# A change to a kernel

A Trainium2 kernel in Tile. Each change is traced through the code before it is run; then its result is given, and at the end why.

## The inputs

From the reference program:

~~~python
D_MODEL = 1024
BATCH = 1
SEQ = 256
DEPTH = 1
CHUNK = 64
EPS = 1e-6
LRU_WIDTH = D_MODEL
LRU_HEADS = 8
LRU_HEAD_DIM = LRU_WIDTH // LRU_HEADS
LRU_CONV = 4
LRU_C = 8.0
CONV_WIDTH = D_MODEL
CONV_GROUPS = 8
CONV_K = 3
N_BRANCHES = 2
IN_COLS = 2 * LRU_WIDTH + 3 * CONV_WIDTH + N_BRANCHES * D_MODEL
PEER_HEADS = 8
PEER_NKEYS = 128
PEER_N = PEER_NKEYS * PEER_NKEYS
PEER_DKEY = 256
PEER_HALF = PEER_DKEY // 2
PEER_TOPK = 16
PEER_BLOCK = 128
DEPTH_2 = 2
N_MIXERS = 4
ROPE_THETA = 500000.0
Q_BLOCK = 128
LN_EPS = 1e-5
RMS_EPS = 1e-6
MAX_POS_OFFSET = 4096
DIFF_HEADS = 8
DIFF_HEAD_DIM = 64
FOX_HEADS = 16
FOX_HEAD_DIM = 64
MLA_HEADS = 16
MLA_NOPE = 64
MLA_ROPE = 32
MLA_V = 64
MLA_Q_RANK = 384
MLA_KV_RANK = 256
MOBA_HEADS = 16
MOBA_HEAD_DIM = 64
MOBA_BLOCK = 256
MOBA_TOPK = 3
MOBA_Q_CHUNK = 32
PARTIAL_ROT = 64 // 4
D_FF = 2816
CONV_WIDTH_2 = 3
DEEPNORM_ALPHA = (2 * DEPTH_2) ** 0.25
DEEPNORM_BETA = (8 * DEPTH_2) ** -0.25
_drawn_inputs = setup_inputs
def setup_inputs(seed=0):
    out = dict(first_inputs(seed))
    for name, value in second_inputs(seed + 1).items():
        if name != "x":
            out[name + "_2"] = value
    return out
def setup_inputs(seed=0):
    import zlib
    import numpy as np
    out = dict(_drawn_inputs(seed))
    spreads = {}
    factors = {'b_a': 37.703,
     'b_x': 25.341,
     'diff_lambda_q2_2': 8.0,
     'diff_lambda_k2_2': 8.0,
     'diff_subln_g_2': 86.277,
     'ffn_conv_b_2': 8.0,
     'diff_lambda_q1_2': 64.0,
     'diff_lambda_k1_2': 8.0}
    for name, (base, spread) in spreads.items():
        noise = np.random.default_rng([zlib.crc32(name.encode()), seed]).standard_normal(out[name].shape)
        drawn = base * np.exp(spread * noise) if base else spread * noise
        out[name] = __import__('jax').numpy.asarray(drawn.astype(out[name].dtype))
    for name, factor in factors.items():
        out[name] = (out[name] * factor).astype(out[name].dtype)
    return out
~~~

## The kernel

This version passes the check below. Parts that the changes do not touch are left out, as marked.

~~~python
import math
from contextlib import ExitStack, contextmanager
import numpy as np
import concourse.bass as bass
import concourse.tile as tile
from concourse import mybir
from concourse._compat import with_exitstack
F32 = mybir.dt.float32
F32R = mybir.dt.float32r
F16 = mybir.dt.float16
BF = mybir.dt.bfloat16
I32 = mybir.dt.int32
U32 = mybir.dt.uint32
AF = mybir.ActivationFunctionType
OP = mybir.AluOpType
AX = mybir.AxisListType
PSUM = bass.MemoryType.PSUM
T = 256
D = 1024
KC = D // 128
DFF = 2816
NF = DFF // 128
ALPHA = 4.0 ** 0.25
# ... lines 24 to 27 left out
NW = 3
X1 = 1
# ... lines 30 to 37 stand in the diff
_PAR = [
    ("norm1_g", 8), ("conv_a_w", 32), ("conv_a_b", 8), ("b_a", 8), ("b_x", 8), ("lam", 8),
    ("conv_b_w", 24), ("norm2_g", 8), ("final_g", 8), ("ln1_g", 16), ("ln1_b", 16),
    ("ln2_g", 16), ("ln2_b", 16), ("fconv_w", 2 * 3 * NF), ("fconv_b", 2 * NF), ("subln", 1),
    ("b_f", 1), ("invf", 1), ("sgn", 1),
]
_OFF = {}
_n = 0
for _k, _w in _PAR:
    _OFF[_k] = _n
# ... lines 48 to 76 left out
):
    nc = tc.nc
    pe, dve, act, pool = nc.tensor, nc.vector, nc.scalar, nc.gpsimd
    cp = ctx.enter_context(tc.tile_pool(name="cp", bufs=1))
    wp = ctx.enter_context(tc.tile_pool(name="wp", bufs=NW))
    sm = ctx.enter_context(tc.tile_pool(name="sm", bufs=2))
    pacc = ctx.enter_context(tc.tile_pool(name="pacc", bufs=1, space=PSUM))
    pw = ctx.enter_context(tc.tile_pool(name="pw", bufs=4, space=PSUM))
    dram = ctx.enter_context(tc.tile_pool(name="dram", bufs=1, space=bass.MemoryType.DRAM))
# ... lines 86 to 132 left out
        ph = st["phase"]
# ... lines 134 to 168 left out
    def weight(key):
        i = st["use"]
        assert order[i][0] == key, (order[i][0], key)
        st["use"] += 1
        w_split(i + NW + st["extra"])
        return splits.pop(i)
    def mm3(o, w, x, start, stop):
        pe.matmul(o, w[0], x[0], start=start, stop=False, skip_group_check=True)
        pe.matmul(o, w[1], x[0], start=False, stop=False, skip_group_check=True)
# ... lines 178 to 213 stand in the diff
        o = _OFF[name] + j
# ... lines 215 to 221 stand in the diff
    sp8 = cp.tile([128, 8], F32, name="sp8")
    tri = cp.tile([128, 128], F32, name="tri")
    one1 = cp.tile([128, 1], F32, name="one1")
    rC = cp.tile([128, T], F32, name="rC")
# ... lines 226 to 245 stand in the diff
    def pump(n):
        bgs["acc"] += n
        while bgs["acc"] >= 1.0:
            bgs["acc"] -= 1.0
# ... lines 250 to 252 left out
    def split2(hi, lo, src):
        act.activation(hi, src, AF.Copy)
        dve.tensor_tensor(lo, src, hi.bitcast(F32), op=OP.subtract)
    def series_log1p(dst, z, shape, pool_, name):
# ... lines 257 to 263 left out
        for k in range(7, 0, -1):
            dve.scalar_tensor_tensor(dst, dst, 1.0 / (2 * k + 1), s2, op0=OP.add, op1=OP.mult)
# ... lines 266 to 271 stand in the diff
    sks = []
    for tag, n, b in (("eb", 4, 2), ("ph", 2, 3), ("pl", 2, 3)):
        for j in range(2):
            t = gp.tile([128, n, 128], F32, tag=tag, name=f"sk{tag}{j}", bufs=b)
            sks += [(t, q, len(sks)) for q in range(n)]
    with tc.tile_pool(name="b1", bufs=1) as b1, tc.tile_pool(name="w1", bufs=X1) as w1:
        w_phase(0, w1, X1)
        def full(name, dt=F32, tag=None):
            return b1.tile([128, KC, T], dt, name=name, tag=tag or name)
# ... lines 281 to 287 left out
        jp = b1.tile([128, 128], I32, name="jp")
        pool.iota(jp, pattern=[[1, 128]], base=0, channel_multiplier=-1)
# ... lines 290 to 296 stand in the diff
        xgh, xgl = full("xgh", F32R, "nh"), full("xgl", F32R, "nl")
        def scaled(c):
# ... lines 299 to 317 stand in the diff
            for j in range(1, ntaps):
                dve.scalar_tensor_tensor(y[:, j:], src[:, :T - j], P_(wname, (ntaps - 1 - j) * 8 + c), y[:, j:],
                                         op0=OP.mult, op1=OP.add)
        XG = 3
        pss = {}
        def xa_proj(c):
# ... lines 324 to 337 stand in the diff
            if c >= XG:
                xa_proj(c)
            ps = pss.pop(c)
# ... lines 341 to 343 left out
            act.activation(xnh[:, c, :], xn, AF.Copy, scale=P_("norm1_g", c))
            dve.scalar_tensor_tensor(xnl[:, c, :], xn, P_("norm1_g", c), xnh[:, c, :].bitcast(F32),
                                     op0=OP.mult, op1=OP.subtract)
# ... lines 347 to 359 stand in the diff
                act.activation(xch[:, c, :], xc[:, c, :], AF.Copy)
                dve.tensor_tensor(xcl[:, c, :], xc[:, c, :], xch[:, c, :].bitcast(F32), op=OP.subtract)
        lamc = PAR[:, _OFF["lam"]:_OFF["lam"] + 8]
# ... lines 363 to 367 left out
        act.activation(zz, ab, AF.Exp, scale=-1.0)
# ... lines 369 to 397 left out
            ls = b1.tile([128, 2], F32, name="ls")
# ... lines 399 to 405 left out
        yb = full("yb")
# ... lines 407 to 424 left out
        ss, rd = full("ss", tag="xch"), full("rd", tag="xcl")
        lru = full("lru")
# ... lines 427 to 458 left out
        for c in range(8):
            W = weight(("in", 40 + c))
# ... lines 461 to 467 left out
        mh, ml = full("mh", F32R, "nh"), full("ml", F32R, "xa")
        acc = new_acc("wo")
        for c in range(8):
            W = weight(("in", 48 + c))
            ps = bank([128, T], f"mb{c}")
# ... lines 473 to 502 stand in the diff
        iE = gp.tile([128, 128, TI], F16, name="iE", bufs=1)
        i1T = gp.tile([128, T], F16, name="i1T", bufs=1)
        i2T = gp.tile([128, T], F16, name="i2T", bufs=1)
# ... lines 506 to 547 left out
        def topk():
# ... lines 549 to 565 left out
            for tt in range(2):
# ... lines 567 to 617 left out
                tp = bank([128, 3, 128], f"tk{tt}")
                for j in range(3):
                    pe.transpose(tp[:, j, :], src3[:, j, :], ident)
                ts = slice(tt * 128, tt * 128 + 128)
# ... lines 622 to 626 left out
        for c in range(17):
            if c < 16:
                W = weight(("q", c))
                ps = bank([128, T], f"q{c}")
# ... lines 631 to 637 stand in the diff
                k = c // 2 - 1
                t = gp.tile([128, T], F32, tag="al", name=f"x2t{k}")
                pool.tensor_tensor(t, hgh[:, k, :].bitcast(F32), hgl[:, k, :].bitcast(F32), op=OP.add)
# ... lines 641 to 699 left out
        acc = new_acc("pv")
        def gated(i):
            o = (i % 32) * T
            ph = gp.tile([128, T], F32R, tag="ph", name=f"ph{i}", bufs=3)
            pl = gp.tile([128, T], F32R, tag="pl", name=f"pl{i}", bufs=3)
            split2(ph, pl, Hs[i // 32][:, o:o + T])
            return ph, pl
# ... lines 707 to 891 stand in the diff
                    v_step(tag, pv, k, xh, xl)
                if n >= 2:
                    scores(n - 2)
                if n >= 3:
                    tp(n - 3)
            for k in range(VS[tag][7], 8):
                v_step(tag, pv, k, xh, xl)
                if k == VS[tag][7]:
                    scores(6)
                    tp(5)
                if k == min(VS[tag][7] + 1, 7):
                    scores(7)
            V = v_done(tag, pv, rows)
            acc = new_acc(tag + "wo")
            tp(6)
            pv_(0, V)
            pv_(1, V)
            pv_(2, V)
            tail, prev = [], None
            for m in range(8):
# ... lines 912 to 927 stand in the diff
        def qk_scores(q, kzj, cterm=None):
            sc = []
            for c in range(2):
                s = bank([128, 384], "s")
                for tt in range(2):
                    n = (tt + 1) * 128
                    o = s[:, 0:128] if tt == 0 else s[:, 128:384]
                    pe.matmul(o, q[:, tt * 128:tt * 128 + 128], kzj[:, c, 0:n], start=True, stop=False,
                              skip_group_check=True)
# ... lines 937 to 941 left out
        def softmax_exp(sc, name, cq=None):
# ... lines 943 to 953 left out
            Z = bp.tile([128, 2, 2], F32, tag="Z", name=name + "Z", bufs=2)
# ... lines 955 to 962 left out
        def transposed(a, name):
            tp = bank([128, 3, 128], name + "tp")
            for j in range(3):
                pe.transpose(tp[:, j, :], a[:, j * 128:(j + 1) * 128], ident)
            aT = bp.tile([128, 3, 128], F32, tag="aT", name=name + "aT", bufs=16)
# ... lines 968 to 970 left out
        rSb = rS.unsqueeze(1).to_broadcast([128, 2, T])
        swap = [(i + 8) % 16 if i < 16 else i for i in range(32)]
        qr, scs, ats, os_, rzs = {}, {}, {}, {}, {}
        def d_proj(n, ps):
            qs = bp.tile([128, 2, T], F32, tag="qs", name=f"qs{n}", bufs=1)
            q2 = bp.tile([128, 2, T], F32, tag="q2", name=f"q2{n}", bufs=3)
            sh = bp.tile([128, 2, T], F32, tag="sh", name=f"sh{n}", bufs=1)
# ... lines 978 to 995 stand in the diff
            w = bp.tile([128, 2], F32, tag="nlz", name=f"nlz{m}", bufs=2)
            dve.scalar_tensor_tensor(w, rz[:, 1, :], nlam, Z[:, 0, :], op0=OP.mult, op1=OP.mult)
# ... lines 998 to 1006 left out
        def d_pv(m, V):
            aT = ats.pop(m)
# ... lines 1009 to 1019 left out
                sq = bp.tile([128, T], F32, tag="sq", name=f"oq{m}{tt}", bufs=3)
# ... lines 1021 to 1026 left out
        def d_ot(m):
# ... lines 1028 to 1033 left out
            ov = op_.rearrange("p a b -> p (a b)")
            act.activation(oh, ov, AF.Copy, scale=g8)
# ... lines 1036 to 1042 stand in the diff
        pf = bp.tile([128, 1], F32, name="pf")
        dve.tensor_copy(pf, pidx)
# ... lines 1045 to 1048 left out
        C3 = bp.tile([128, T], BF, name="C3")
# ... lines 1050 to 1075 stand in the diff
            z2 = bp.tile([128, 2, 16], F32, name="fz2")
            fe = bp.tile([128, 2, 16], F32, name="fe")
            lg = bp.tile([128, 2, 16], F32, name="lg")
            act.activation(z2, zt, AF.Copy)
            dve.scalar_tensor_tensor(fe, z2, -1.0, z2, op0=OP.mult, op1=OP.max)
            act.activation(fe, fe, AF.Exp, scale=-1.0)
            series_log1p(lg, fe, [128, 2, 16], bp, "fl")
            dve.scalar_tensor_tensor(lg, z2, 0.0, lg, op0=OP.min, op1=OP.subtract)
            cps = bank([16, T], "fcs")
            pe.matmul(cps[:, 0:128], lg[:, 0, :], tri, start=True, stop=True, skip_group_check=True)
            pe.matmul(cps[:, 128:256], lg[:, 0, :], one1.to_broadcast([128, 128]), start=False, stop=False,
                      skip_group_check=True)
            pe.matmul(cps[:, 128:256], lg[:, 1, :], tri, start=False, stop=True, skip_group_check=True)
            cT = bp.tile([16, T], F32, name="cT")
            c1 = bp.tile([16, T], F32, name="fc1")
            c2t = bp.tile([16, T], BF, name="c2t")
            act.activation(cT, cps, AF.Copy)
            dve.tensor_copy(C3[0:16, :], cT)
            dve.tensor_tensor(c1, cT, C3[0:16, :], op=OP.subtract)
            dve.tensor_copy(c2t, c1)
            dve.tensor_copy(C3[32:48, :], c1)
            dve.tensor_tensor(c1, c1, c2t, op=OP.subtract)
            dve.tensor_copy(C3[64:80, :], c1)
            cqp = bank([128, 2, 16], "cqp")
# ... lines 1100 to 1122 stand in the diff
            sc = qk_scores(qr.pop(m), kz[m % 3], cterm)
            scs[m], rzs[m], _ = softmax_exp(sc, f"f{m}", cq[:, 2 * m:2 * m + 2, :])
        def f_tp(m):
            p = scs.pop(m)
            ats[m] = [transposed(p[:, c, :], f"f{m}{c}") for c in range(2)]
        def f_pv(m, V):
# ... lines 1129 to 1140 left out
        def f_ot(m):
            oS = os_.pop(m)
            op_ = bank([128, 2, 128], f"ft{m}")
            for tt in range(2):
                pe.transpose(op_[:, tt, :], oS[:, tt].rearrange("p a b -> p (a b)"), ident)
            oh = bp.tile([128, T], F32R, tag="oh", name=f"foh{m}", bufs=3)
# ... lines 1147 to 1155 stand in the diff
    def cols(v):
# ... lines 1157 to 1207 left out
def kernel(**inputs):
# ... lines 1209 to 1212 left out
    args = [nc.dram_tensor(f"in_{k}_dram", a.shape, mybir.dt.from_np(a.dtype), kind="ExternalInput").ap()
            for k, a in arrays.items()]
    args.append(nc.dram_tensor("out_0_dram", (128, KC, T), F32, kind="ExternalOutput").ap())
# ... lines 1216 to 1220 left out
~~~

## The check

Each version is built for the chip and then run in the instruction-level simulator with its race detector on. The run must end, and the outputs must be finite and agree with the reference within bounds. A version can fail by a data race, a semaphore race, a deadlock, NaN or inf, wrong values, a read of memory that it has not written, or a refusal by the build. The simulator fills memory that was never written with NaN and refuses most reads of bytes that still belong to an earlier tile. Tile gives a tile its slot at its first write; tiles of one tag take their slots in the order in which the code first writes them, while other ready work may be reordered; a deadlock over slots is found when the kernel is built.

## Change 1, to the kernel above

~~~diff
--- before.py
+++ after.py
@@ -30,8 +30,6 @@
 PK = 1.6
 PG = 1.6
 X3 = 3
-AL = 3
-FL = 2
 VS = {"d": (0, 0, 1, 2, 3, 4, 4, 5), "f": (0, 0, 2, 3, 4, 5, 6, 7)}
 NEG = -1.0e30
 LAM_INIT = 0.8 - 0.6 * math.exp(-0.3 * 0)
@@ -178,36 +176,27 @@
         pe.matmul(o, w[0], x[1], start=False, stop=stop, skip_group_check=True)
     def bank(shape, name, dt=F32):
         return pw.tile(shape, dt, tag="w", name=name)
-    def proj(o, W, xh, xl, wide=False):
+    def proj(o, W, xh, xl):
         for k in range(KC):
             s = slice(k * 128, (k + 1) * 128)
-            x_ = (xh[k][:, 0:T + 2], xl[k][:, 0:T + 2]) if wide else (xh[:, k, :], xl[:, k, :])
-            mm3(o, (W[0][:, s], W[1][:, s]), x_, k == 0, k == KC - 1)
-    def proj_group(outs, Ws, xh, xl, per_bank=1):
-        for k in range(KC):
-            s = slice(k * 128, (k + 1) * 128)
-            for j, (o, W) in enumerate(zip(outs, Ws)):
-                mm3(o, (W[0][:, s], W[1][:, s]), (xh[:, k, :], xl[:, k, :]), k == 0 and j % per_bank == 0,
-                    k == KC - 1)
+            mm3(o, (W[0][:, s], W[1][:, s]), (xh[:, k, :], xl[:, k, :]), k == 0, k == KC - 1)
     def new_acc(name):
-        return [pacc.tile([128, 2, T], F32, tag=f"acc{j}", name=f"{name}{j}") for j in range(4)]
-    def add_k(acc, W, ph, pl, first, last):
-        for d in range(8):
-            s = slice(d * 128, (d + 1) * 128)
-            mm3(acc[d // 2][:, d % 2, :], (W[0][:, s], W[1][:, s]), (ph, pl), first and d % 2 == 0, last)
-    def finish(acc, Wa, pa, Wb, pb, after):
-        def part(W, p, d, last):
-            s = slice(d * 128, (d + 1) * 128)
-            mm3(acc[d // 2][:, d % 2, :], (W[0][:, s], W[1][:, s]), p, False, last)
-        for d in range(4):
-            part(Wa, pa, d, False)
-        for j in range(4):
-            part(Wb, pb, 2 * j, True)
-            part(Wb, pb, 2 * j + 1, True)
-            if j < 2:
-                part(Wa, pa, 2 * j + 4, False)
-                part(Wa, pa, 2 * j + 5, False)
-            after(j)
+        return [pacc.tile([128, 512], F32, tag=f"acc{j}", name=f"{name}{j}") for j in range(4)]
+    def add_part(acc, W, p, tt, halves, first, last):
+        ts = slice(tt * 128, tt * 128 + 128)
+        for x_, w_, f, l in ((p[0], W[0], first, False), (p[1], W[0], False, False), (p[0], W[1], False, last)):
+            for nh in halves:
+                pe.matmul(acc[2 * tt + nh], x_[:, ts], w_[:, nh * 512:nh * 512 + 512], start=f, stop=l,
+                          skip_group_check=True)
+    def add_k(acc, W, p, first, last):
+        for tt in range(2):
+            add_part(acc, W, p, tt, (0, 1), first, last)
+    def finish(acc, tail, after):
+        for tt, halves in ((0, (0, 1)), (1, (0,)), (1, (1,))):
+            for j, (W, p) in enumerate(tail):
+                add_part(acc, W, p, tt, halves, False, j == len(tail) - 1)
+            for nh in halves:
+                after(tt, nh)
     xt0 = cp.tile([128, NPAR], F32, name="par_sb")
     PAR = xt0
     def P_(name, j=0, p=128):
@@ -215,7 +204,6 @@
         return PAR[:p, o:o + 1]
     ident = cp.tile([128, 128], F32, name="ident")
     identb = cp.tile([128, 128], BF, name="identb")
-    ones = cp.tile([128, 128], F32, name="ones")
     maskb = cp.tile([128, 128], BF, name="maskb")
     nhalf = cp.tile([128, 2], F32, name="nhalf")
     sp4 = cp.tile([128, 8], F32, name="sp4")
@@ -226,20 +214,24 @@
     rS = cp.tile([128, T], F32, name="rS")
     nlam = cp.tile([128, 1], F32, name="nlam")
     g8 = cp.tile([128, 1], F32, name="g8")
-    def stats_add(ps, sq, c):
-        for tt in range(2):
-            pe.matmul(ps[:, tt, :], sq[:, tt * 128:(tt + 1) * 128], ones, start=(c == 0 and tt == 0),
-                      stop=(c == KC - 1), skip_group_check=True)
-    def rstd_bcast(ps, eps, name, rb=None, keep=None):
+    def rstd(ss, eps, name, keep=None):
         m = sm.tile([128, 2], F32, tag="ms", name=name + "m")
-        dve.tensor_scalar(m, ps[:, :, 0], eps, None, op0=OP.add)
+        dve.tensor_tensor(m, ss[:, :, 0], ss[:, :, 1], op=OP.add)
+        dve.tensor_scalar(m, m, 1.0 / D, eps, op0=OP.mult, op1=OP.add)
         r = (keep or sm).tile([128, 2], F32, tag="rs", name=name + "r")
         pool.tensor_tensor(r, m, nhalf, op=OP.pow)
-        rb = bank([128, T], name + "b") if rb is None else rb
+        return r
+    def bcast(r, rb):
         for tt in range(2):
             pe.matmul(rb[:, tt * 128:(tt + 1) * 128], r[:, tt:tt + 1].to_broadcast([128, 128]), ident,
                       start=tt == 0, stop=True, skip_group_check=True)
-        return rb, r
+        return rb
+    def turn(tp, src, tt, chunks):
+        for c in chunks:
+            pe.transpose(tp[c // 2][:, c % 2, tt * 128:tt * 128 + 128], src[:, tt, c * 128:c * 128 + 128], ident)
+    def turn_banks(name):
+        return [pacc.tile([128, 2, T], F32, tag=f"acc{j}", name=f"{name}{j}") if j < 2 else
+                bank([128, 2, T], f"{name}{j}") for j in range(4)]
     bgs = {"gen": None, "acc": 0.0}
     def background(gen):
         bgs["gen"], bgs["acc"] = gen, 0.0
@@ -266,6 +258,11 @@
         dve.tensor_scalar(dst, dst, 1.0, 2.0, op0=OP.add, op1=OP.mult)
         dve.tensor_tensor(dst, dst, s, op=OP.mult)
     hdram = dram.tile([128, 8 * T], F32, name="hdram")
+    h3dram = dram.tile([128, 8 * T], F32, name="h3dram")
+    rows = dram.tile([72, 128], F32, name="rows")
+    def row_bcast(t, name, li=0):
+        j = (_OFF[name] - _OFF["final_g"]) // 8 + li
+        nc.sync.dma_start(t, rows[8 * j:8 * j + 8, :].rearrange("a b -> (a b)").partition_broadcast(128))
     pctx = ExitStack()
     xp = ctx.enter_context(tc.tile_pool(name="xp", bufs=1))
     gp = pctx.enter_context(tc.tile_pool(name="gp", bufs=2))
@@ -290,7 +287,6 @@
         dve.tensor_scalar(ident, jp, 0.0, None, op0=OP.is_equal)
         dve.tensor_scalar(identb, jp, 0.0, None, op0=OP.is_equal)
         dve.tensor_scalar(maskb, jp, 0.0, NEG, op0=OP.is_gt, op1=OP.mult)
-        dve.memset(ones, 1.0 / D)
         dve.memset(nhalf, -0.5)
         dve.tensor_scalar(tri, jp, 0.0, None, op0=OP.is_ge)
         dve.memset(one1, 1.0)
@@ -299,19 +295,29 @@
             act.activation(xgh[:, c, :], x[:, c, :], AF.Copy, scale=P_("norm1_g", c))
             dve.scalar_tensor_tensor(xgl[:, c, :], x[:, c, :], P_("norm1_g", c), xgh[:, c, :].bitcast(F32),
                                      op0=OP.mult, op1=OP.subtract)
-        sqp = pacc.tile([128, 2, 128], F32, tag="acc0", name="n1s")
-        sqs = full("sqs", tag="yb")
-        def square(c):
-            act.activation(sqs[:, c, :], x[:, c, :], AF.Square)
-        for c in range(2):
-            square(c)
+        xps = [pacc.tile([128, 4, 128], F32, tag=f"acc{j}", name=f"xps{j}") for j in range(4)]
+        junk = full("junk", tag="yb").rearrange("p a b -> p (a b)")[:, 0:512]
+        ss1 = b1.tile([128, 2, 2], F32, name="ss1")
+        def x_turn(nh):
+            for tt in range(2):
+                for c in range(4):
+                    pe.transpose(xps[2 * tt + nh][:, c, :], x[:, 4 * nh + c, tt * 128:tt * 128 + 128], ident)
+        def x_sums(nh):
+            for tt in range(2):
+                act.activation(junk, xps[2 * tt + nh].rearrange("p a b -> p (a b)"), AF.Square,
+                               accum_out=ss1[:, tt, nh:nh + 1])
+        x_turn(0)
         for c in range(2):
             scaled(c)
         w_split(1)
-        for c in range(2, KC):
-            square(c)
+        for c in range(2, 4):
+            scaled(c)
+        x_turn(1)
+        x_sums(0)
+        for c in range(4, KC):
             scaled(c)
         w_split(2)
+        x_sums(1)
         xnh, xnl = full("xnh", F32R), full("xnl", F32R)
         xa, xc, xch, xcl = full("xa"), full("xc"), full("xch", F32R), full("xcl", F32R)
         def conv_taps(y, src, wname, ntaps, c):
@@ -324,14 +330,9 @@
             W = weight(("in", c))
             pss[c] = bank([128, T], f"xa{c}")
             proj(pss[c], W, xgh, xgl)
-        for c in range(KC):
-            if c == 3:
-                xa_proj(0)
-            if c == 5:
-                xa_proj(1)
-            stats_add(sqp, sqs[:, c, :], c)
-        xa_proj(2)
-        rb, _ = rstd_bcast(sqp, 1e-6, "n1", pacc.tile([128, T], F32, tag="acc1", name="n1b"))
+        for c in range(XG):
+            xa_proj(c)
+        rb = bcast(rstd(ss1, 1e-6, "n1"), bank([128, T], "n1b"))
         rB = b1.tile([128, T], F32, name="rB")
         act.activation(rB, rb, AF.Copy)
         for c in range(8):
@@ -347,13 +348,23 @@
         for t, q, c in sks:
             if q == 0:
                 nc.sync.dma_start(t, skT[:, c:c + t.shape[1], :])
+        o = _OFF["final_g"]
+        rt = bank([72, 128], "rt")
+        pe.transpose(rt, PAR[:, o:o + 72], ident)
+        rsb = full("rsb", tag="lru")[0:72, 0, 0:128]
+        act.activation(rsb, rt, AF.Copy)
+        nc.sync.dma_start(rows, rsb)
         vb = full("vb", tag="nh")
+        xk = full("xk", tag="x").rearrange("p a b -> p (a b)").rearrange("p (t d) -> p t d", t=2)
         for c in range(8):
             W = weight(("in", 16 + c))
             ps = bank([128, T], f"vb{c}")
             proj(ps, W, xnh, xnl)
             act.activation(vb[:, c, :], ps, AF.Copy)
             with paced():
+                if c < 4:
+                    dve.tensor_copy(xk[:, c // 2, c % 2 * 512:c % 2 * 512 + 512],
+                                    xps[c].rearrange("p a b -> p (a b)"))
                 act.activation(xc[:, c, :], xa[:, c, :], AF.Identity, scale=P_("conv_a_w", 24 + c),
                                bias=P_("conv_a_b", c))
                 conv_taps(xc[:, c, :], xa[:, c, :], "conv_a_w", 4, c)
@@ -473,30 +484,39 @@
             proj(ps, W, xnh, xnl)
             if c >= 2:
                 W = weight(("wo", c - 2))
-                add_k(acc, W, mh[:, c - 2, :], ml[:, c - 2, :], c == 2, False)
+                add_k(acc, W, (mh[:, c - 2, :], ml[:, c - 2, :]), c == 2, False)
             gg = b1.tile([128, T], F32, tag="gg", name=f"sb{c}", bufs=2)
             act.activation(gg, ps, AF.Sigmoid)
             dve.tensor_tensor(gg, gg, yb[:, c, :], op=OP.mult)
             dve.tensor_tensor(gg, gg, lru[:, c, :], op=OP.add)
             split2(mh[:, c, :], ml[:, c, :], gg)
-        h = full("h", tag="xcl")
-        sqs = full("sqs2", tag="yb")
+        hk = b1.tile([128, 2, D], F32, name="hk", tag="xcl")
         hgh = xp.tile([128, KC, T], F32R, name="hgh", tag="xh")
         hgl = xp.tile([128, KC, T], F32R, name="hgl", tag="xl")
-        st2 = {}
-        def res1(j):
-            if j == 0:
-                st2["ps"] = pacc.tile([128, 2, 128], F32, tag="acc0", name="n2s")
-            for c in (2 * j, 2 * j + 1):
-                dve.tensor_tensor(h[:, c, :], x[:, c, :], acc[j][:, c % 2, :], op=OP.add)
-                act.activation(hgh[:, c, :], h[:, c, :], AF.Copy, scale=P_("norm2_g", c))
-                dve.scalar_tensor_tensor(hgl[:, c, :], h[:, c, :], P_("norm2_g", c), hgh[:, c, :].bitcast(F32),
-                                         op0=OP.mult, op1=OP.subtract)
-                act.activation(sqs[:, c, :], h[:, c, :], AF.Square)
-                stats_add(st2["ps"], sqs[:, c, :], c)
-        Wa, Wb = weight(("wo", 6)), weight(("wo", 7))
-        finish(acc, Wa, (mh[:, 6, :], ml[:, 6, :]), Wb, (mh[:, 7, :], ml[:, 7, :]), res1)
-        nc.sync.dma_start(hdram, h.rearrange("p a b -> p (a b)"))
+        ss2 = gp.tile([128, 2, 2], F32, name="ss2", bufs=1)
+        def residual(hk, xk, acc, ss, junk, tp):
+            def after(tt, nh):
+                ns = slice(nh * 512, nh * 512 + 512)
+                dve.tensor_tensor(hk[:, tt, ns], xk[:, tt, ns], acc[2 * tt + nh], op=OP.add)
+                act.activation(junk, hk[:, tt, ns], AF.Square, accum_out=ss[:, tt, nh:nh + 1])
+                if (tt, nh) == (0, 1):
+                    tp.extend(turn_banks("tp"))
+                    turn(tp, hk, 0, range(8))
+                elif tt == 1:
+                    turn(tp, hk, 1, range(4 * nh, 4 * nh + 4))
+            return after
+        def gained(tp, xh, xl, gname):
+            for c in range(8):
+                src = tp[c // 2][:, c % 2, :]
+                act.activation(xh[:, c, :], src, AF.Copy, scale=P_(gname, c))
+                dve.scalar_tensor_tensor(xl[:, c, :], src, P_(gname, c), xh[:, c, :].bitcast(F32), op0=OP.mult,
+                                         op1=OP.subtract)
+        tail = [(weight(("wo", k)), (mh[:, k, :], ml[:, k, :])) for k in (6, 7)]
+        tp = []
+        junk = full("junk2", tag="yb").rearrange("p a b -> p (a b)")[:, 0:512]
+        finish(acc, tail, residual(hk, xk, acc, ss2, junk, tp))
+        gained(tp, hgh, hgl, "norm2_g")
+        nc.sync.dma_start(hdram, hk.rearrange("p a b -> p (a b)"))
     with pctx:
         w_phase(1, None, 0)
         hp = pctx.enter_context(tc.tile_pool(name="hp", bufs=4))
@@ -631,7 +651,8 @@
                 proj(ps, W, hgh, hgl)
                 act.activation(qT[:, c, :], ps, AF.Copy)
             if c == 1:
-                rb, r2 = rstd_bcast(st2["ps"], 1e-6, "n2", pacc.tile([128, T], F32, tag="acc1", name="n2b"))
+                r2 = rstd(ss2, 1e-6, "n2")
+                rb = bcast(r2, pacc.tile([128, T], F32, tag="acc3", name="n2b"))
                 rB2 = gp.tile([128, T], F32, tag="ah", name="rB2")
                 act.activation(rB2, rb, AF.Copy)
             if c >= 2 and c % 2 == 0 and c <= 16:
@@ -707,185 +728,140 @@
         for i in range(126):
             if i == 64:
                 pump(1000)
-            ph, pl = gated(i)
+            p = gated(i)
             W = weight(("v", i))
-            add_k(acc, W, ph, pl, i == 0, False)
+            add_k(acc, W, p, i == 0, False)
             pump(PG)
         Hr = hp.tile([128, 8192], F32, tag="H", name="Hr")
-        h = Hr[:, 0:2048].rearrange("p (a b) -> p a b", a=8)
+        hk = Hr[:, 0:2048].rearrange("p (a b) -> p a b", a=2)
         nc.sync.dma_start(Hr[:, 0:2048], hdram)
-        st3 = {}
         xh = xp.tile([128, KC, T], F32R, name="x3h", tag="xh")
         xl = xp.tile([128, KC, T], F32R, name="x3l", tag="xl")
-        def res2(j):
-            if j == 0:
-                st3["ps"] = pacc.tile([128, 2, 128], F32, tag="acc0", name="n3s")
-            for c in (2 * j, 2 * j + 1):
-                dve.tensor_tensor(h[:, c, :], h[:, c, :], acc[j][:, c % 2, :], op=OP.add)
-                act.activation(xh[:, c, :], h[:, c, :], AF.Copy, scale=P_("final_g", c))
-                dve.scalar_tensor_tensor(xl[:, c, :], h[:, c, :], P_("final_g", c), xh[:, c, :].bitcast(F32),
-                                         op0=OP.mult, op1=OP.subtract)
-                sq = Hr[:, 2048 + c * T:2048 + (c + 1) * T]
-                act.activation(sq, h[:, c, :], AF.Square)
-                stats_add(st3["ps"], sq, c)
+        ss3 = gp.tile([128, 2, 2], F32, name="ss3", bufs=1)
         pa, pb = gated(126), gated(127)
-        finish(acc, weight(("v", 126)), pa, weight(("v", 127)), pb, res2)
-        rb3, r3 = rstd_bcast(st3["ps"], 1e-6, "n3", pacc.tile([128, T], F32, tag="acc3", name="n3b"), cp)
+        tail = [(weight(("v", 126)), pa), (weight(("v", 127)), pb)]
+        tp = []
+        finish(acc, tail, residual(hk, hk, acc, ss3, Hr[:, 2048:2560], tp))
+        gained(tp, xh, xl, "final_g")
+        nc.sync.dma_start(h3dram, Hr[:, 0:2048])
+        r3 = rstd(ss3, 1e-6, "n3", cp)
+        rb3 = bcast(r3, pacc.tile([128, T], F32, tag="acc3", name="n3b"))
         dve.tensor_tensor(rC, rC, rb3, op=OP.mult)
         dve.tensor_tensor(rS, rS, rb3, op=OP.mult)
     with ExitStack() as b2ctx:
         w3 = b2ctx.enter_context(tc.tile_pool(name="w3", bufs=X3))
         bp = b2ctx.enter_context(tc.tile_pool(name="bp", bufs=1))
         w_phase(2, w3, X3)
-        def act_full(name, dt=F32, tag=None, bufs=1):
-            return bp.tile([128, KC, T], dt, name=name, tag=tag or name, bufs=bufs)
-        h = act_full("hres2", tag="h", bufs=2)
-        rB3 = bp.tile([128, T], F32, name="rB3", tag="fy", bufs=3)
-        act.activation(rB3, rb3, AF.Copy)
-        x3h, x3l = xh, xl
-        bsp = [bp.tile([128, 64], F32R, name=f"bsp{j}") for j in range(2)]
-        o = _OFF["ln1_g"]
-        split2(bsp[0], bsp[1], PAR[:, o:o + 64])
-        def layer_norm(acc, tail, h, gname, bname, li, lead=None, full_x=False):
-            last = lead is None
-            z = act_full(f"z{gname}{li}", tag="h", bufs=2)
-            sqs = xp.tile([128, KC, T], F32, name=f"lq{gname}{li}", tag="xl")
-            uh, ul, mm = [], [], {}
-            if not last:
+        g3 = bp.tile([128, D], F32, name="g3", tag="rowg")
+        row_bcast(g3, "final_g")
+        def tokens(name):
+            return bp.tile([128, 2, D], F32, name=name, tag="h", bufs=2)
+        def row_pair(li, n):
+            t = [bp.tile([128, D], F32, name=f"row{x}{n}{li}", tag=f"row{x}") for x in "gb"]
+            for x, r in zip("gb", t):
+                row_bcast(r, f"ln{n}_{x}", li)
+            return t
+        def layer_norm(acc, tail, h, li, n, rows_=None):
+            name = f"ln{n}{li}"
+            z = tokens("z" + name)
+            s = bp.tile([128, 2, 2], F32, tag="lns", name="s" + name)
+            q = bp.tile([128, 2, 2], F32, tag="lnq", name="q" + name)
+            nm = bp.tile([128, 2], F32, tag="lnm", name="nm" + name)
+            vr = bp.tile([128, 2], F32, tag="lnv", name="vr" + name)
+            r = bp.tile([128, 2], F32, tag="lnr", name="r" + name)
+            tp = []
+            def after(tt, nh):
+                ns = slice(nh * 512, nh * 512 + 512)
+                dve.scalar_tensor_tensor(z[:, tt, ns], h[:, tt, ns], ALPHA, acc[2 * tt + nh], op0=OP.mult, op1=OP.add,
+                                         accum_out=s[:, tt, nh:nh + 1])
+                if nh == 0:
+                    return
+                t1 = slice(tt, tt + 1)
+                dve.tensor_scalar(nm[:, t1], s[:, tt, 0:1], s[:, tt, 1:2], -1.0 / D, op0=OP.add, op1=OP.mult)
+                for j in range(2):
+                    js = slice(j * 512, j * 512 + 512)
+                    junk = bp.tile([128, 512], F32, tag="junk", name=f"j{name}{tt}{j}", bufs=2)
+                    act.activation(junk, z[:, tt, js], AF.Square, bias=nm[:, t1], accum_out=q[:, tt, j:j + 1])
+                if rows_:
+                    dve.scalar_tensor_tensor(z[:, tt, :], z[:, tt, :], nm[:, t1], rows_[0], op0=OP.add, op1=OP.mult)
+                dve.tensor_tensor(vr[:, t1], q[:, tt, 0:1], q[:, tt, 1:2], op=OP.add)
+                dve.tensor_scalar(vr[:, t1], vr[:, t1], 1.0 / D, 1e-5, op0=OP.mult, op1=OP.add)
+                pool.tensor_tensor(r[:, t1], vr[:, t1], nhalf[:, t1], op=OP.pow)
+                if tt == 0:
+                    tp.extend(turn_banks("tp" + name))
+                for j in range(2):
+                    js = slice(j * 512, j * 512 + 512)
+                    if rows_:
+                        dve.scalar_tensor_tensor(z[:, tt, js], z[:, tt, js], r[:, t1], rows_[1][:, js], op0=OP.mult,
+                                                 op1=OP.add)
+                    else:
+                        dve.tensor_scalar(z[:, tt, js], z[:, tt, js], nm[:, t1], r[:, t1], op0=OP.add, op1=OP.mult)
+                    turn(tp, z, tt, range(4 * j, 4 * j + 4))
+            finish(acc, tail, after)
+            if rows_ is None:
+                o = xp.tile([128, KC, T], F32, name="o", tag="xh")
                 for c in range(8):
-                    k = _OFF[bname] + 8 * li + c - _OFF["ln1_g"]
-                    for t, u in ((0, uh), (1, ul)):
-                        u.append(bp.tile([128, 3 * 128], F32R, tag="aT", name=f"u{t}{gname}{li}{c}", bufs=16))
-                        pool.tensor_copy(u[c][:, T:T + 2], bsp[t][:, k:k + 1].to_broadcast([128, 2]))
-            def res(j):
-                if j == 0:
-                    mm["mB"] = pacc.tile([128, T], F32, tag="acc0", name=f"mB{gname}{li}")
-                for c in (2 * j, 2 * j + 1):
-                    dve.scalar_tensor_tensor(z[:, c, :], h[:, c, :], ALPHA, acc[j][:, c % 2, :], op0=OP.mult,
-                                             op1=OP.add)
-                    pe.matmul(mm["mB"], ones, z[:, c, :], start=c == 0, stop=c == 7)
-            finish(acc, *tail, res)
-            sqp = pacc.tile([128, 2, 128], F32, tag="acc1", name=f"ls{gname}{li}")
+                    g_, b_, src = P_(f"ln{n}_g", 8 * li + c), P_(f"ln{n}_b", 8 * li + c), tp[c // 2][:, c % 2, :]
+                    if c % 2:
+                        dve.tensor_scalar(o[:, c, :], src, g_, b_, op0=OP.mult, op1=OP.add)
+                    else:
+                        act.activation(o[:, c, :], src, AF.Identity, scale=g_, bias=b_)
+                    (nc.sync if c % 2 else nc.scalar).dma_start(out[:, c, :], o[:, c, :])
+                return None
+            xh = xp.tile([128, KC, T], F32R, name="xh" + name, tag="xh")
+            xl = xp.tile([128, KC, T], F32R, name="xl" + name, tag="xl")
             for c in range(8):
-                dve.tensor_tensor(z[:, c, :], z[:, c, :], mm["mB"], op=OP.subtract)
-                if not last:
-                    g_ = P_(gname, 8 * li + c)
-                    act.activation(uh[c][:, 0:T], z[:, c, :], AF.Copy, scale=g_)
-                    dve.scalar_tensor_tensor(ul[c][:, 0:T], z[:, c, :], g_, uh[c][:, 0:T].bitcast(F32), op0=OP.mult,
-                                             op1=OP.subtract)
-                act.activation(sqs[:, c, :], z[:, c, :], AF.Square)
-                stats_add(sqp, sqs[:, c, :], c)
-            rb, _ = rstd_bcast(sqp, 1e-5, f"l{gname}{li}",
-                               pacc.tile([128, T], F32, tag="acc2", name=f"rb{gname}{li}"))
-            rB = rb
-            if not last:
-                rB = bp.tile([128, T], F32, tag="rB", name=f"rB{gname}{li}")
-                act.activation(rB, rb, AF.Copy)
-                lead(uh, ul, rB)
-            def scaled(c):
-                return dve.scalar_tensor_tensor(z[:, c, :], z[:, c, :], P_(gname, 8 * li + c), rB, op0=OP.mult,
-                                                op1=OP.mult)
-            def offset(c):
-                act.activation(z[:, c, :], z[:, c, :], AF.Identity, bias=P_(bname, 8 * li + c))
-            if last:
-                for c in range(8):
-                    scaled(c)
-                    offset(c)
-                    (nc.sync if c % 2 else nc.scalar).dma_start(out[:, c, :], z[:, c, :])
-                return None
-            if full_x:
-                xh = xp.tile([128, KC, T], F32R, name=f"xh{gname}{li}", tag="xh")
-                xl = xp.tile([128, KC, T], F32R, name=f"xl{gname}{li}", tag="xl")
-                for c in range(8):
-                    b_ = P_(bname, 8 * li + c)
-                    scaled(c)
-                    act.activation(xh[:, c, :], z[:, c, :], AF.Identity, bias=b_)
-                    dve.scalar_tensor_tensor(xl[:, c, :], z[:, c, :], b_, xh[:, c, :].bitcast(F32), op0=OP.add,
-                                             op1=OP.subtract)
-                for c in range(8):
-                    offset(c)
-                return z, xh, xl, rB
-            def rest(c, ins):
-                with tc.issue_after(ins):
-                    scaled(c)
-                offset(c)
-            return z, uh, ul, rB, rest
-        def lead_proj(W, uh, ul, name, tag=None):
-            ps = pacc.tile([128, T + 2], F32, tag=tag, name=name) if tag else bank([128, T + 2], name)
-            proj(ps, W, uh, ul, True)
-            return ps
-        def lead_evac(ps, rB, name):
-            t = bp.tile([128, T], F32, tag="sq", name=name, bufs=3)
-            wb = bp.tile([128, 1], F32, tag="wb", name=name + "b", bufs=4)
-            dve.tensor_tensor(t, ps[:, 0:T], rB, op=OP.mult)
-            act.activation(wb, ps[:, T:T + 1], AF.Copy)
-            return t, wb
-        def ffn_chunk(uh, ul, i, c):
-            return [lead_proj(weight((f"{key}{i}", c)), uh, ul, f"{key}{i}_{c}") for key in ("fg", "fu")]
-        def ffn(uh, ul, rB, i, outs, rest):
+                split2(xh[:, c, :], xl[:, c, :], tp[c // 2][:, c % 2, :])
+            return z, xh, xl
+        def ffn(xh, xl, i):
             acc = new_acc(f"ff{i}")
             prods = {}
             for c in range(NF):
-                pg, pu = outs.pop(0) if outs else ffn_chunk(uh, ul, i, c)
+                pg, pu = bank([128, T], f"fg{i}_{c}"), bank([128, T], f"fu{i}_{c}")
+                proj(pg, weight((f"fg{i}", c)), xh, xl)
+                proj(pu, weight((f"fu{i}", c)), xh, xl)
                 if c >= 2:
                     W = weight((f"fo{i}", c - 2))
-                    add_k(acc, W, *prods.pop(c - 2), c == 2, False)
-                g, wb = lead_evac(pg, rB, f"pg{i}_{c}")
-                act.activation(g, g, AF.Identity, bias=wb)
-                u, wbu = lead_evac(pu, rB, f"pu{i}_{c}")
+                    add_k(acc, W, prods.pop(c - 2), c == 2, False)
                 y = bp.tile([128, T], F32, tag="fy", name=f"fy{i}_{c}", bufs=3)
                 ph = bp.tile([128, T], F32R, tag="fph", name=f"fph{i}_{c}", bufs=4)
                 pl = bp.tile([128, T], F32R, tag="fpl", name=f"fpl{i}_{c}", bufs=4)
-                act.activation(y, g, AF.Identity, scale=P_("fconv_w", (i * 3 + 2) * NF + c),
+                act.activation(y, pg, AF.Identity, scale=P_("fconv_w", (i * 3 + 2) * NF + c),
                                bias=P_("fconv_b", i * NF + c))
                 for j in (1, 2):
-                    dve.scalar_tensor_tensor(y[:, j:], g[:, :T - j], P_("fconv_w", (i * 3 + 2 - j) * NF + c),
+                    dve.scalar_tensor_tensor(y[:, j:], pg[:, :T - j], P_("fconv_w", (i * 3 + 2 - j) * NF + c),
                                              y[:, j:], op0=OP.mult, op1=OP.add)
                 act.activation(y, y, AF.Silu)
-                j = dve.scalar_tensor_tensor(y, u, wbu, y, op0=OP.add, op1=OP.mult)
-                if 4 <= c < 12:
-                    rest(c - 4, j.ins)
+                dve.tensor_tensor(y, pu, y, op=OP.mult)
                 split2(ph, pl, y)
                 prods[c] = (ph, pl)
-            tail = []
-            for k in (NF - 2, NF - 1):
-                tail += [weight((f"fo{i}", k)), prods.pop(k)]
+            tail = [(weight((f"fo{i}", k)), prods.pop(k)) for k in (NF - 2, NF - 1)]
             return acc, tail
-        def ffn_layer(acc, tail, h, i):
-            outs = []
-            def lead(uh, ul, rB):
-                for c in range(FL):
-                    outs.append(ffn_chunk(uh, ul, i, c))
-            h, uh, ul, rB, rest = layer_norm(acc, tail, h, "ln1_g", "ln1_b", i, lead)
-            return h, *ffn(uh, ul, rB, i, outs, rest)
         def v_step(tag, pv, k, xh, xl):
             W = weight((tag + "v", k))
             for tt in range(2):
                 ts = slice(tt * 128, tt * 128 + 128)
                 for nh in range(2):
                     ns = slice(nh * 512, nh * 512 + 512)
-                    o = pv[tt * 2 + nh].rearrange("p a b -> p (a b)")
+                    o = pv[tt * 2 + nh]
                     x_ = (xh[:, k, ts], xl[:, k, ts])
                     pe.matmul(o, x_[0], W[0][:, ns], start=k == 0, stop=False, skip_group_check=True)
                     pe.matmul(o, x_[0], W[1][:, ns], start=False, stop=False, skip_group_check=True)
                     pe.matmul(o, x_[1], W[0][:, ns], start=False, stop=k == 7, skip_group_check=True)
         def v_done(tag, pv, rows):
-            V = bp.tile([128, 2, D], F32, tag="V", name=tag + "V")
+            V = tokens(tag + "V")
             for nh in range(2):
                 for tt in range(2):
-                    act.activation(V[:, tt, nh * 512:nh * 512 + 512], pv[tt * 2 + nh].rearrange("p a b -> p (a b)"),
-                                   AF.Copy, scale=1.0 if rows is None else rows[:, tt:tt + 1])
+                    act.activation(V[:, tt, nh * 512:nh * 512 + 512], pv[tt * 2 + nh], AF.Copy,
+                                   scale=1.0 if rows is None else rows[:, tt:tt + 1])
             return V
-        def attention(tag, xh, xl, after_proj, scores, tp, pv_, ot, rows=None, leads=None):
+        def attention(tag, xh, xl, after_proj, scores, tp, pv_, ot, rows=None):
             pv = new_acc(tag + "pv")
             for n in range(8):
-                if leads is not None and n < len(leads):
-                    after_proj(n, leads[n], True)
-                else:
-                    p = bank([128, 2, T], f"{tag}qk{n}")
-                    for j in range(2):
-                        proj(p[:, j, :], weight((tag + "qk"[j], n)), xh, xl)
-                    after_proj(n, p)
+                p = bank([128, 2, T], f"{tag}qk{n}")
+                for j in range(2):
+                    proj(p[:, j, :], weight((tag + "qk"[j], n)), xh, xl)
+                after_proj(n, p)
                 if n == 0:
                     continue
                 for k in range(VS[tag][n - 1], VS[tag][n]):
@@ -912,16 +888,18 @@
                 o = ot(m)
                 if prev is not None:
                     if m <= 6:
-                        add_k(acc, weight((tag + "o", m - 1)), *prev, m == 1, False)
+                        add_k(acc, weight((tag + "o", m - 1)), prev, m == 1, False)
                     else:
-                        tail += [weight((tag + "o", m - 1)), prev]
+                        tail.append((weight((tag + "o", m - 1)), prev))
                 prev = o
                 if m == 2:
                     tp(7)
                 if m + 3 < 8:
                     pv_(m + 3, V)
-            tail += [weight((tag + "o", 7)), prev]
+            tail.append((weight((tag + "o", 7)), prev))
             return acc, tail
+        h3 = tokens("h3")
+        nc.sync.dma_start(h3.rearrange("p a b -> p (a b)"), h3dram)
         kz = [bp.tile([128, 2, T], F32, name=f"kz{j}") for j in range(3)]
         for j in range(3):
             pool.memset(kz[j], 0.0)
@@ -978,18 +956,18 @@
             act.activation(qs, ps, AF.Copy)
             dve.stream_shuffle(sh.rearrange("p a b -> p (a b)"), qs.rearrange("p a b -> p (a b)"), swap)
             pool.tensor_tensor(q2, qs, rCb, op=OP.mult)
-            i = pool.tensor_tensor(sh, sh, rSb, op=OP.mult)
-            dve.tensor_tensor(q2, q2, sh, op=OP.add)
+            pool.tensor_tensor(sh, sh, rSb, op=OP.mult)
+            i = dve.tensor_tensor(q2, q2, sh, op=OP.add)
             kk = kz[n % 3]
             for c in range(2):
                 hp_ = slice(c * 64, c * 64 + 64)
                 act.activation(kk[hp_, c, :], q2[hp_, 1, :], AF.Copy)
             qr[n] = q2[:, 0, :]
-            if n >= 2:
+            if n == 2:
                 with tc.issue_after(i.ins):
-                    for c in ((2, 3), (4,), (5,), (6, 7), (0,), (1,))[n - 2]:
-                        pool.tensor_tensor(h[:, c, :], x3h[:, c, :].bitcast(F32), x3l[:, c, :].bitcast(F32), op=OP.add)
-                        pool.tensor_tensor(h[:, c, :], h[:, c, :], rB3, op=OP.mult)
+                    for tt in range(2):
+                        dve.scalar_tensor_tensor(h3[:, tt, :], h3[:, tt, :], r3[:, tt:tt + 1], g3, op0=OP.mult,
+                                                 op1=OP.mult)
         def d_scores(m):
             sc = qk_scores(qr.pop(m), kz[m % 3])
             p, rz, Z = softmax_exp(sc, f"d{m}")
@@ -1036,7 +1014,8 @@
             dve.scalar_tensor_tensor(ol, ov, g8, oh.bitcast(F32), op0=OP.mult, op1=OP.subtract)
             return oh, ol
         acc, tail = attention("d", xh, xl, d_proj, d_scores, d_tp, d_pv, d_ot, r3)
-        h, acc, tail = ffn_layer(acc, tail, h, 0)
+        h, xh, xl = layer_norm(acc, tail, h3, 0, 1, row_pair(0, 1))
+        acc, tail = ffn(xh, xl, 0)
         pidx = bp.tile([128, 1], I32, name="pidx")
         pool.iota(pidx, pattern=[[0, 1]], base=0, channel_multiplier=1)
         dve.tensor_scalar(pidx, pidx, 31, None, op0=OP.bitwise_and)
@@ -1050,26 +1029,16 @@
         pool.memset(C3, 0.0)
         ff = bp.tile([128, KC, 16], F32, name="ff")
         nc.sync.dma_start(ff, f_f)
-        leads, fst = [], {}
         ffs = [bp.tile([128, KC, 16], F32R, name=f"ffs{j}") for j in range(2)]
         split2(ffs[0], ffs[1], ff)
-        def f_lead(uh, ul, rB):
-            fst["fp"] = pacc.tile([16, T + 2], F32, tag="acc3", name="fp")
-            for k in range(KC):
-                mm3(fst["fp"], (ffs[0][:, k, :], ffs[1][:, k, :]), (uh[k][:, 0:T + 2], ul[k][:, 0:T + 2]), k == 0,
-                    k == KC - 1)
-            for n in range(AL):
-                leads.append([lead_proj(weight(("f" + "qk"[j], n)), uh, ul, f"fl{n}{j}",
-                                        f"acc{j}" if n == 2 else None) for j in range(2)])
-        h, xh, xl, frB = layer_norm(acc, tail, h, "ln2_g", "ln2_b", 0, f_lead, True)
+        h, xh, xl = layer_norm(acc, tail, h, 0, 2, row_pair(0, 2))
         cq = bp.tile([128, 16, 2], F32, name="cq")
         def forget():
-            fp = fst["fp"]
+            fp = bank([16, T], "fp")
+            for k in range(KC):
+                mm3(fp, (ffs[0][:, k, :], ffs[1][:, k, :]), (xh[:, k, :], xl[:, k, :]), k == 0, k == KC - 1)
             fz = bp.tile([16, T], F32, name="fz")
-            fb = bp.tile([16, 1], F32, name="fb")
-            dve.tensor_tensor(fb, fp[:, T:T + 1], P_("b_f", 0, 16), op=OP.add)
-            dve.tensor_tensor(fz, fp[:, 0:T], frB[0:16, :], op=OP.mult)
-            dve.tensor_scalar(fz, fz, fb, None, op0=OP.add)
+            dve.tensor_scalar(fz, fp, P_("b_f", 0, 16), None, op0=OP.add)
             zt = bank([128, 2, 16], "fzt")
             for tt in range(2):
                 pe.transpose(zt[:, tt, :], fz[:, tt * 128:tt * 128 + 128], ident[0:16, 0:16])
@@ -1100,23 +1069,15 @@
             for tt in range(2):
                 pe.transpose(cqp[:, tt, :], cT[:, tt * 128:tt * 128 + 128], ident[0:16, 0:16])
             act.activation(cq.rearrange("p h t -> p t h"), cqp, AF.Copy)
-        def f_proj(n, ps, led=False):
+        def f_proj(n, ps):
+            if n == 0:
+                forget()
             qq = bp.tile([128, T], F32, tag="q2", name=f"fqq{n}", bufs=3)
-            if led:
-                q_, wq = lead_evac(ps[0], frB, f"flq{n}")
-                act.activation(qq, q_, AF.Identity, bias=wq)
-                k_, wk = lead_evac(ps[1], frB, f"flk{n}")
-            else:
-                act.activation(qq, ps[:, 0, :], AF.Copy)
+            act.activation(qq, ps[:, 0, :], AF.Copy)
             for c in range(2):
                 hp_ = slice(c * 64, c * 64 + 64)
-                if led:
-                    act.activation(kz[n % 3][hp_, c, :], k_[hp_, :], AF.Identity, bias=wk[hp_, :])
-                else:
-                    act.activation(kz[n % 3][hp_, c, :], ps[hp_, 1, :], AF.Copy)
+                act.activation(kz[n % 3][hp_, c, :], ps[hp_, 1, :], AF.Copy)
             qr[n] = qq
-            if n == 0:
-                forget()
         def f_scores(m):
             def cterm(o, c, nn):
                 pe.matmul(o, sel[:, 2 * m + c, :], C3[:, 0:nn], start=False, stop=False, skip_group_check=True)
@@ -1147,9 +1108,10 @@
             ol = bp.tile([128, T], F32R, tag="ol", name=f"fol{m}", bufs=3)
             split2(oh, ol, op_.rearrange("p a b -> p (a b)"))
             return oh, ol
-        acc, tail = attention("f", xh, xl, f_proj, f_scores, f_tp, f_pv, f_ot, None, leads)
-        h, acc, tail = ffn_layer(acc, tail, h, 1)
-        layer_norm(acc, tail, h, "ln2_g", "ln2_b", 1)
+        acc, tail = attention("f", xh, xl, f_proj, f_scores, f_tp, f_pv, f_ot)
+        h, xh, xl = layer_norm(acc, tail, h, 1, 1, row_pair(1, 1))
+        acc, tail = ffn(xh, xl, 1)
+        layer_norm(acc, tail, h, 1, 2)
 def _layout(a):
     A = {k: np.asarray(v) for k, v in a.items()}
     f = np.float32
~~~

### Trace

1. The hunks, in order.
- Constants `AL`, `FL` go.
- `proj`, `add_k` and `finish` are rewritten. Accumulators become four `[128, 512]` banks with tokens on partitions, index `2*tt+nh`.
- `ones` and `stats_add` go. `rstd`, `bcast`, `turn` and `turn_banks` come.
- DRAM tiles `h3dram` and `rows` and the helper `row_bcast` are added.
- Norm 1: `xps` on acc0..3, `junk` on tag yb, `ss1`, and `n1b` in a pw bank.
- `rt`, `rsb` (tag lru) and `xk` (tag x) are added. The first residual uses `hk` (tag xcl) and `ss2`.
- Second residual: `ss3`, `h3dram`, `r3`.
- Phase 2: `tokens` (tag h, 2 slots), tags rowg, rowb, junk and ln*. `layer_norm` and `ffn` are rewritten, and leads are removed from attention, `forget` and `f_proj`.

2. Accumulator algebra. The old form used `W[:, d*128..]` as stationary and p as moving, giving out[feature, token], so W is [k, feature]. The new form is `pe.matmul(acc[2*tt+nh], x_[:, ts], w_[:, nh*512:...])`, with x_ [k, 128 tokens] and w_ [k, 512], giving [token, feature]. The terms are hi·hi, lo·hi, hi·lo, the same three as `mm3`. Each output is 512 fp32 = 2 KiB, one bank. `start` is set only on the first term of the first k, once per bank, and covers the whole bank. The Trainium skill's PSUM page says that such a start clears the bank's bits over the written quadrants. No other group shares the bank, so no partial sum is lost.

3. `finish`. Trip 1 (tt=0, halves 0,1): both tail entries go to acc0 and acc1, the last with stop, then after(0,0) and after(0,1). Trip 2: acc2, after(1,0). Trip 3: acc3, after(1,1). Every bank gets both tails exactly once.

4. Can `turn_banks` take a bank still in use? In `residual` it runs at (0,1), after the DVE reads of acc[0] and acc[1] have been written in code. tp0 and tp1 take acc0 and acc1, tp2 and tp3 take two of pw's four slots; acc2 and acc3 stay. Their remaining matmuls do not need tp. tp[c//2][:, c%2, tt*128..] is 2×256 fp32, one bank. tt=0 fills c 0..7, (1,0) fills c 0..3 and (1,1) fills c 4..7, so every column is written before `gained`. Transposes with start in a shared bank clear bits, not data, and nothing accumulates there. In `layer_norm` the turn runs at nh=1, again after acc[0] and acc[1] were read. Closed.

5. Norm 1. x_turn(0) writes xps0 and xps2 with chunks 0..3; x_turn(1) writes xps1 and xps3 with chunks 4..7. `ident` is written just above. x_sums puts sums in ss1[:, tt, nh], all four cells, before `rstd` reads both columns, scales by 1/D and adds eps. pw holds xa0, xa1, xa2 and n1b: four slots. c=3 needs one more, and n1b frees at the rB copy on ACT, which needs no other pw slot. No cycle.

6. `xk` on tag x. Printed reads of x are the scaled copies and x_turn; lines 341-343 precede. The old residual read `x[:, c, :]` and now reads xk. The copy for c<4 gives xk[:, c//2, (c%2)*512..] = xps[c], with c=2tt+nh, which matches. These copies free acc0..3 before `new_acc("wo")`. Lines 369-458 are left out; whether they read x is not shown.

7. `rows`. The parameters from final_g are 8+16+16+16+16 = 72 columns. The transpose of PAR[:, o:o+72] is [72,128], row r = column r, so rows 8j..8j+7 flattened give feature c*128+p. For ln1_g, li=1: offset 8, j = 1+1 = 2, rows 16..23, equal to columns 8..15 of ln1_g. For ln2_b, li=0: 56//8 = 7, rows 56..63, right. rsb uses lru's slot before `lru` is written, and the slot waits for the DMA.

8. Removed names. `ones` was used in printed code only by `stats_add` and the old `layer_norm`, both gone. `AL` and `FL` likewise. Lines 399-405, near `ls`, are left out, so nothing can be said there.

9. Weight order, checked by the assert in `weight`. Old ffn: fg/fu 0 and 1 by leads, then fg2, fu2, fo0. New: c=0, c=1, then fg2, fu2, fo0: equal. Old f attention: qk 0,1,2 as leads, then at n=1 `range(0,0)` and at n=2 `range(0,2)` gives v0, v1. New: qk0, qk1, no v, qk2, v0, v1: equal. Tails: wo 6,7; v 126,127; fo 20,21; o 6,7, unchanged. The assert holds.

10. Second residual. hdram was written from hk as (tt, d), and Hr[:, 0:2048] is viewed with a=2: same layout. It runs in place, then `turn`, then the h3dram store. The square's junk at 2048:2560 is outside 0:2048. The acc3 bank for n3b is free after after(1,1). n2b on acc3 likewise waits only for the first residual's acc3 read.

11. h3. It is loaded as (tt, d), then multiplied at n==2 by r3[:, tt] and g3 along features: h·rstd·gain, which `rB3` times x3 gave before. The projections still use xh without rstd, with rC and rS carrying rb3 and V scaled by rows=r3. Consistent.

12. Tag h with 2 slots. First writes: h3, dV, z10, z20, fV, z11, z21. z10 needs dV free: its last read is pv_(7), before the output tail. z20 needs h3 free: read last by ln1. fV needs z10 free: read last by ln2. z11 needs fV free, z21 needs z20 free. Never three alive, so no slot cycle. rowg: g3 is read at n==2 only, then each pair follows after its layer's reads.

13. LayerNorm arithmetic. s has both halves' sums; nm = (s0+s1)·(-1/D) = -mean. Square with bias nm sums to q over both halves, and eps is added after 1/D. The z squares are read before z is overwritten. With rows: (z+nm)·g, then ·r+b. Without: (z+nm)·r, transpose, ·g+b per feature partition. `r` by pow -0.5, with nhalf two columns wide. DVE operations take at most one PSUM input (acc, or tp), the limit on the Trainium skill's PSUM page; Pool touches only SBUF. The final tile o is [128, KC, T], matching out.

14. `ffn` and `forget`. The DVE reads pg or pu with y in SBUF. Two banks per chunk against four; the leftover tp2 and tp3 free after split2. In f_proj(0), p is held while fp, fzt, fcs and cqp pass through: p plus at most three, each freed without waiting for p. `forget` reads the outer xh, bound by ln2 before attention("f"). The bias is added without frB because xh is now fully normalised. Correct.

15. Space in phase 2. Added: rowg 4096 + rowb 4096 + junk 4096 + five small. Removed: V 8192, rB 1024, bsp 512, wb, fb, and ones 512 in cp. Net about +2 KiB. The total depends on w3, wp and left-out tiles, so it cannot be formed.

16. Weighing. No printed step gives a fault. The riskiest new access is V and z sharing two slots of tag h with the residual; it closes because `finish` comes after the last `pv_(m + 3, V)`. The remaining doubt is space and left-out reads of x or ones. A pass is forecast.

Verdict before the run: it passes the check (chance of passing: 84 in 100).

### Result

The version passed the check. It also gave the right result on a Trainium2 chip.

## Why change 1 passed

A near version was refused by the build:

~~~text
ValueError: Not enough space for pool "w1" with 12 kb per partition, max_allocated=0 in MemoryType.SB. There was 5.0625 kb per partition left
  Pool allocated at kernel.py:273
  line 1174, in kernel: kernel_body(tc, *args)
~~~

From that version to this one (the hunks that bear on the fault; 5 others are left out):

~~~diff
--- before.py
+++ after.py
@@ -295,7 +296,6 @@
             dve.scalar_tensor_tensor(xgl[:, c, :], x[:, c, :], P_("norm1_g", c), xgh[:, c, :].bitcast(F32),
                                      op0=OP.mult, op1=OP.subtract)
-        xk = b1.tile([128, 2, D], F32, name="xk")
         xps = [pacc.tile([128, 4, 128], F32, tag=f"acc{j}", name=f"xps{j}") for j in range(4)]
-        junk = b1.tile([128, 512], F32, name="junk")
+        junk = full("junk", tag="yb").rearrange("p a b -> p (a b)")[:, 0:512]
         ss1 = b1.tile([128, 2, 2], F32, name="ss1")
         def x_turn(nh):
@@ -352,8 +352,9 @@
         rt = bank([72, 128], "rt")
         pe.transpose(rt, PAR[:, o:o + 72], ident)
-        rsb = b1.tile([72, 128], F32, name="rsb")
+        rsb = full("rsb", tag="lru")[0:72, 0, 0:128]
         act.activation(rsb, rt, AF.Copy)
         nc.sync.dma_start(rows, rsb)
         vb = full("vb", tag="nh")
+        xk = full("xk", tag="x").rearrange("p a b -> p (a b)").rearrange("p (t d) -> p t d", t=2)
         for c in range(8):
             W = weight(("in", 16 + c))
@@ -737,10 +739,10 @@
         xl = xp.tile([128, KC, T], F32R, name="x3l", tag="xl")
         ss3 = gp.tile([128, 2, 2], F32, name="ss3", bufs=1)
-        h3 = xp.tile([128, 2, D], F32, name="h3", tag="h3")
         pa, pb = gated(126), gated(127)
         tail = [(weight(("v", 126)), pa), (weight(("v", 127)), pb)]
         tp = []
-        finish(acc, tail, residual(h3, hk, acc, ss3, Hr[:, 2048:2560], tp))
+        finish(acc, tail, residual(hk, hk, acc, ss3, Hr[:, 2048:2560], tp))
         gained(tp, xh, xl, "final_g")
+        nc.sync.dma_start(h3dram, Hr[:, 0:2048])
         r3 = rstd(ss3, 1e-6, "n3", cp)
         rb3 = bcast(r3, pacc.tile([128, T], F32, tag="acc3", name="n3b"))
~~~

Space for `w1` was the point at which the build refused the near version. The message says `w1` needs 12 KiB per partition and 5.0625 was left, short by 6.9375. In the near version `b1` held three tiles of its own: `xk` (2 × 1024 × 4 = 8 KiB), `junk` (2 KiB) and `rsb` (0.5 KiB).

Here `xk = full("xk", tag="x")`, `junk = full("junk", tag="yb")` and `rsb = full("rsb", tag="lru")` use slots that `b1` already had. That returns 10.5 KiB, which alone would leave 15.5625 against 12. The `h3` tile removed from `xp` was another 8 KiB, likely counted too, as `xp` is opened earlier.

The rule is in the message: a pool must fit in what the earlier pools leave.

The sharing needs old contents dead. For `xk`, the printed feature-major reads of `x` are the scaled copies and `x_turn`, both earlier, and the residual now reads `xk`. Accumulation holds because each accumulator fills a whole 2 KiB bank and only its first term starts it, as the Trainium skill's PSUM page requires.

The trace in hindsight. The forecast was right. Steps 2, 6, 7 and 12 carry it: banks, reused slots, row indices and tag h. Step 8 is false: "used in printed code only by `stats_add` and the old `layer_norm`"; `dve.memset(ones, 1.0 / D)` used it too, and is removed. Step 15 recounts to about +2 KiB, but it covers phase 2 only. No step weighed `b1` beside `w1`, where the near version failed; this change adds only the 16-byte `ss1` tile there. Steps 6 and 8 rested on left-out lines for further reads of `x` and `ones`; the pass settles both, and the open space total.

To carry over. When a layout change adds a staging tile in a pool opened before another pool, count its bytes against what the later pool needs. Where it borrows a tag instead, list the last read of the old contents.
